# A change to a kernel

A Trainium2 kernel in raw Bass. Each change is traced through the code before it is run; then its result is given, and at the end why.

## The inputs

From the reference program:

~~~python
D_MODEL = 1024
BATCH = 1
SEQ = 256
DEPTH = 1
GRID_W = 64
HEAD_DIM = 64
NA_HEADS = 8
NA_WIN_H = 8
NA_WIN_W = 16
GQA_HEADS = 8
GQA_KV_HEADS = 2
Q_BLOCK = 128
ROPE_THETA = 10000.0
PEER_HEADS = 8
PEER_NKEYS = 128
PEER_EXPERTS = PEER_NKEYS * PEER_NKEYS
PEER_QDIM = 256
PEER_HALF = PEER_QDIM // 2
PEER_TOPK = 16
PEER_CHUNK = 128
EPS = 1e-6
NA_WIDTH = NA_HEADS * HEAD_DIM
GQA_Q_WIDTH = GQA_HEADS * HEAD_DIM
GQA_KV_WIDTH = GQA_KV_HEADS * HEAD_DIM
IN_SPLITS = (NA_WIDTH, NA_WIDTH, NA_WIDTH, GQA_Q_WIDTH, GQA_KV_WIDTH, GQA_KV_WIDTH, D_MODEL, D_MODEL)
IN_WIDTH = sum(IN_SPLITS)
IN_SPLIT_POINTS = tuple(int(p) for p in np.cumsum(IN_SPLITS)[:-1])
GDN_HEADS = 4
GDN_DK = 128
GDN_DV = 128
HG_HEADS = 4
HG_DK = 128
HG_DV = 128
GDN_QK = GDN_HEADS * GDN_DK
GDN_V = GDN_HEADS * GDN_DV
HG_K = HG_HEADS * HG_DK
HG_V = HG_HEADS * HG_DV
D_MIX = GDN_V + HG_V
D_IN = 2 * GDN_QK + 2 * GDN_V + 2 * GDN_HEADS + 2 * HG_K + 2 * HG_V
CONV_K = 4
CHUNK = 64
N_EXPERTS = 64
def setup_inputs(seed=0):
    out = dict(first_inputs(seed))
    for name, value in second_inputs(seed + 1).items():
        if name != "x":
            out[name + "_2"] = value
    return out
def setup_inputs(seed=0):
    import zlib
    import numpy as np
    out = dict(_drawn_inputs(seed))
    spreads = {}
    factors = {'norm1_w_2': 3.744,
     'gdn_norm_w_2': 34.458,
     'hg_lb_2': 8.0,
     'hg_norm_w_2': 28.356,
     'final_norm_w_2': 8.798,
     'norm2_w_2': 8.0,
     'router_bias_2': 7.302}
    for name, (base, spread) in spreads.items():
        noise = np.random.default_rng([zlib.crc32(name.encode()), seed]).standard_normal(out[name].shape)
        drawn = base * np.exp(spread * noise) if base else spread * noise
        out[name] = jnp.asarray(drawn.astype(out[name].dtype))
    for name, factor in factors.items():
        out[name] = (out[name] * factor).astype(out[name].dtype)
    return out
~~~

## The kernel

This version passes the check below. Parts that the changes do not touch are left out, as marked.

~~~python
from contextlib import ExitStack
import numpy as np
import concourse.bass as bass
from concourse import mybir
F32 = mybir.dt.float32
F32R = mybir.dt.float32r
U32 = mybir.dt.uint32
I32 = mybir.dt.int32
BF16 = mybir.dt.bfloat16
ALU = mybir.AluOpType
ACT = mybir.ActivationFunctionType
AX = mybir.AxisListType.X
P = 128
# ... lines 14 to 19 left out
CONSTS = [("ident", 128), ("ones", 128), ("triu", 128), ("level", 7 * 128), ("sel", 4 * 128), ("cos", 128),
          ("sin", 128), ("iota", 128), ("eps", 1), ("one", 1), ("strict", 128), ("tok", 2), ("tok8", 2)]
VECS = [("c", 8), ("conv", 48), ("lb", 8), ("w8", 64), ("alog", 4), ("dt", 4)]
ROWS = [("n1", 1024), ("n2", 1024), ("qn", 64), ("kn", 64), ("nf", 1024), ("n1b", 1024), ("gdn", 128), ("hg", 512), ("n2b", 1024),
        ("rb", 64), ("fin", 1024)]
def offsets(spec):
    at, out = 0, {}
    for name, n in spec:
        out[name] = (at, n)
        at += n
    return out, at
# ... lines 31 to 37 stand in the diff
             "folded": ("best", 4), "lists back": ("mod back", 16), "vt": ("qp", 8),
             "shared act": ("c act", 1), "h mm": ("scores", 32), "v turned": ("weights turned", 32),
             "gates turned": ("yk turned", 4), "kk": ("merge mm", 8), "g out": ("out mm", 4), "sums": ("key mm", 8),
             "logits": ("mod mm", 8), "lmk": ("max", 32), "lb": ("yk", 4),
             "x back": ("x kept", 16), "gates block 0": ("spilled 0", 128), "gates block 1": ("spilled 1", 128),
             "choices": ("rope turned", 3), "sig": ("w_in ev a", 10), "turned choices": ("mod", 8), "quad": ("yt", 4), "quad mm": ("values", 32),
             "quad ev": ("key scores", 8), "h qe": ("gated", 8), "updated": ("merged", 8),
             "entered": ("b_ada", 16), "d act": ("sl", 0), "d gated": ("hd", 0), "d down": ("yb", 0)}
class Sems:
    def __init__(self, nc, ctx):
        self.nc, self.ctx, self.made = nc, ctx, {}
    def base(self, name):
        return CONTINUES[name][1] if name in CONTINUES else 0
    def __call__(self, name):
        name = CONTINUES[name][0] if name in CONTINUES else name
# ... lines 53 to 55 left out
class Own:
    def __init__(self, eng, sems, name, count=()):
        self.e, self.sems, self.name, self.count, self.at = eng, sems, name, dict(count), None
    def step(self, inst, signal=None):
        signal = signal or self.name
        self.count[signal] = self.count.get(signal, 0) + 1
        inst.then_inc(self.sems(signal), 1)
        self.at = (signal, self.count[signal])
    def last(self):
        if self.at:
            self.wait_ge(*self.at)
    def wait_ge(self, signal, value):
        self.e.wait_ge(self.sems(signal), self.sems.base(signal) + value)
    def pass_fence(self):
        self.last()
        self.e.sem_inc(self.sems("fence"), 1)
    def fence(self, n, others):
        self.last()
        self.e.sem_inc(self.sems("fence"), 1)
        self.e.wait_ge(self.sems("fence"), n)
class Arena:
    def __init__(self, t, size):
        self.t, self.size, self.at = t, size, 0
# ... lines 79 to 90 left out
def program(nc, I, out):
    ctx = ExitStack()
    with ctx:
# ... lines 94 to 129 left out
        mem = Arena(big, SIZE)
# ... lines 131 to 134 left out
        SM = mem(192)
        base0 = mem.at
        assert base0 == MOD_AT
        MOD = mem(6144)
# ... lines 139 to 145 left out
        def row(name):
            a, n = RO[name]
            return I["rows"][0:1, a:a + n].to_broadcast([P, n])
        def bc(a, shape):
            return a.to_broadcast(shape)
        ident, ones, eps, iota = const("ident"), const("ones"), const("eps"), const("iota")
        TOK8 = const("tok8")
        strict, TOK, triu = const("strict"), const("tok"), const("triu")
        level = const("level").rearrange("p (k n) -> p k n", k=7)
        SC = SM[:, 0:2]
        units, at = [], {}
# ... lines 157 to 208 left out
        before = len(units)
# ... lines 210 to 235 left out
        def bank(b):
            return ps[:, b, :]
        def half_(t):
            return slice(t * 128, (t + 1) * 128)
# ... lines 240 to 249 left out
        def scaled_V(V, call, t, dst, src, gain, signal=None):
# ... lines 251 to 264 left out
        def turn_A(A, call, pairs):
            for t in range(2):
                for q in range(2):
                    A.wait_ge("turned", 4 * call + 2 * t + q + 1)
                    A.step(A.e.activation(pairs[:, 0, 4 * q:4 * q + 4, half_(t)], tiles(2 * t + q, 4), ACT.Copy), "turn hi")
        def turn_whole_A(A, call, whole, pair=None):
            for t in range(2):
                for q in range(2):
                    A.wait_ge("turned", 4 * call + 2 * t + q + 1)
# ... lines 274 to 315 left out
        mem.at = base0
# ... lines 317 to 319 left out
        mem.at = base0
# ... lines 321 to 332 left out
        mem.at = mark2 + 4864
# ... lines 334 to 336 left out
        mem.at = mark2 + 7936
# ... lines 338 to 352 left out
        def first_A(A):
            A.e.dma_start(CST, I["consts"]).then_inc(s("const"), 16)
            A.e.dma_start(NR0, row("n1")).then_inc(s("row n"), 16)
# ... lines 356 to 363 left out
        def first_V(V):
# ... lines 365 to 367 left out
            V.wait_ge("row n", 16)
# ... lines 369 to 377 left out
        def w_in_T(T):
            for j in range(9):
                if j == 8:
                    T.wait_ge("w_in ev v", 1)
                linear_T(T, HTR0, WR0, "w_in", j, 4 <= j, 2 if j == 8 else j)
        def w_in_A(A):
            A.e.dma_start(BIAS, I["na_bias"]).then_inc(s("bias"), 16)
            A.e.dma_start(RW[:, 0:64], row("qn")).then_inc(s("row rope"), 16)
            A.e.dma_start(RW[:, 64:128], row("kn")).then_inc(s("row rope"), 16)
# ... lines 387 to 423 left out
        def squares_V(V, hs, signal=None):
# ... lines 425 to 428 left out
        def rope_V(V):
            V.wait_ge("rope root", 1)
            V.wait_ge("row rope", 32)
# ... lines 432 to 459 left out
            V.step(V.e.tensor_copy(R2[:, :, 11:12, :], R2[:, :, 8:9, :]), "rope")
# ... lines 461 to 466 left out
        def rope_A(A, n):
            A.wait_ge("rope turned", 2 * n + 1)
            A.step(A.e.activation(QT[:, :, n * 128:(n + 1) * 128], tiles(7, 4), ACT.Copy, scale=0.125),
                   "rope root")
        def rope_keys_V(V):
            V.wait_ge("rope turned", 2)
# ... lines 473 to 512 left out
        def mod_A(A, n):
            A.wait_ge("mod mm", n + 1)
# ... lines 515 to 520 left out
        mem.at = mark2
        YT = mem(2, 4, 256)
        YK = mem(512)
        SB = mem(2, 256)
# ... lines 525 to 534 left out
        def attend_T(T):
            T.wait_ge("w_in ev a", 2)
            T.wait_ge("w_in ev v", 2)
            for i in range(NW_ + 4):
                if i < NW_:
# ... lines 540 to 543 left out
                    else:
                        if i == 16:
                            T.wait_ge("rope root", 3)
                            T.wait_ge("rope", 2)
                        q = QT[lo:lo + 64, h // 2, t * 128:(t + 1) * 128]
                        k = KT[lo:lo + 64, 0 if h // 4 == h % 2 else 1, :]
                    if i >= 2:
                        T.wait_ge("exp", i - 1)
                    T.step(T.e.matmul(bank(i % 2)[:, 0:256], q, k, start=True, stop=True), "scores")
                if 2 <= i <= NW_ + 1:
                    j = i - 2
                    if j == 0:
                        T.wait_ge("w_in ev v", 6)
                    T.wait_ge("exp", j + 1)
# ... lines 558 to 563 left out
                if 3 <= i < NW_ + 3:
# ... lines 565 to 570 left out
                    if j == 8:
                        T.wait_ge("rope root", 3)
# ... lines 573 to 579 left out
                if i == 9:
                    T.wait_ge("rope", 1)
                    T.wait_ge("w_in ev v", 7)
                    rope_T(T, 0)
                if i == 10:
                    T.wait_ge("w_in ev a", 4)
                    rope_T(T, 2)
                    T.wait_ge("rope root", 2)
                    rope_T(T, 1)
                for n in SUMS_AT.get(i, ()):
                    if n >= 2:
                        T.wait_ge("mod", n - 1)
                    else:
                        T.wait_ge("mod part", 16)
                        T.wait_ge("w_in ev a", 9 + n)
# ... lines 595 to 601 left out
        def attend_A(A):
            A.wait_ge("rope ss", 1)
            A.step(A.e.activation(ss, ss, ACT.Sqrt, bias=eps, scale=1.0 / 64), "rope root")
            for i in range(NW_ + 3):
                if i < NW_:
                    kind, t, h = work[i]
                    src = SB[:, i % 2, :] if kind == 0 else bank(i % 2)[:, 0:256]
                    A.wait_ge("max", i + 1)
                    if i >= 4:
                        A.wait_ge("weights turned", i - 3)
                    A.step(A.e.activation(EB[:, i % 4, :], src, ACT.Exp, bias=MX[:, i:i + 1], accum_out=LS[:, i:i + 1]),
                           "exp")
                if 2 <= i <= NW_ + 1 and copied(i - 2)[0] == "et a":
                    j = i - 2
                    A.wait_ge("weights turned", j + 1)
# ... lines 617 to 627 left out
                if i == NW_:
                    A.wait_ge("w_in ev a", 10)
# ... lines 630 to 635 left out
            A.e.dma_start(modrow, MOD0[0:1, :]).then_inc(s("mod stored"), 16)
        def attend_V(V):
            V.wait_ge("bias", 16)
            turning = rope_V(V)
            for i in range(NW_ + 4):
                if i < NW_:
# ... lines 642 to 644 left out
                    if kind == 0:
                        if i >= 2:
                            V.wait_ge("exp", i - 1)
# ... lines 648 to 653 left out
                if 2 <= i <= NW_ + 1 and copied(i - 2)[0] == "et v":
                    j = i - 2
                    V.wait_ge("weights turned", j + 1)
# ... lines 657 to 667 left out
                if 3 <= i < NW_ + 3 and work[i - 3][2] == 7:
# ... lines 669 to 672 left out
                    V.wait_ge("exp", j + 1)
                    V.step(V.e.reciprocal(r, LS[:, j - 7:j + 1]))
                    V.wait_ge("values", j + 1)
                    if g:
                        V.wait_ge("yk turned", g)
# ... lines 678 to 681 left out
                if i >= 4 and work[i - 4][2] == 7:
                    kind, t, h = work[i - 4]
                    g = (i - 4) // 8
                    V.wait_ge("yk turned", g + 1)
                    V.step(V.e.tensor_copy(YT[:, kind, :, t * 128:(t + 1) * 128], tiles(6 + g % 2, 4)), "yt")
        SK = big[:, SK_AT:SK_AT + 2048].rearrange("p (a b) -> p a b", a=16)
        def merge_T(T):
            T.wait_ge("yt", 4)
            T.wait_ge("mod", 8)
# ... lines 691 to 728 left out
        def merge_A(A):
            A.step(A.e.activation(SM[:, 180:181], eps, ACT.Sqrt))
            A.wait_ge("yt", 4)
            A.e.dma_start(NR1, row("n2")).then_inc(s("row n2"), 16)
# ... lines 733 to 736 left out
        mem.at = base
# ... lines 738 to 740 left out
        mem.at = base0
# ... lines 742 to 751 left out
        mem.at = base0 + (NA - SHIFT) * 256 - 9984
# ... lines 753 to 858 left out
        def keys_V(V):
            V.wait_ge("row n2", 16)
# ... lines 861 to 903 left out
        def gates_V(V, g):
# ... lines 905 to 907 left out
            V.wait_ge("best exp", g + 1)
# ... lines 909 to 915 left out
        def quad_V(V, n):
            b = quad_buffer(n)
            V.wait_ge("turned choices", n // 32 + 1)
# ... lines 919 to 926 left out
        mem.at = base
# ... lines 928 to 932 left out
        mem.at = SIZE - 2048
# ... lines 934 to 948 left out
        def peer_T(T):
            T.wait_ge("key scores", 8)
            for q, (kind, i) in enumerate(seq):
# ... lines 952 to 978 left out
                if kind == "u" and i < NA:
                    for n in QUADS_OF[i]:
                        T.wait_ge("quad", n + 1)
                        if n >= 2:
                            T.wait_ge("quad ev", n - 1)
# ... lines 984 to 989 left out
        def peer_A(A):
            for q, (kind, i) in enumerate(seq):
# ... lines 992 to 999 left out
                if kind == "u":
# ... lines 1001 to 1016 left out
                    for n in QUADS_OF[i] if i < NA else ():
                        r = n // 4
                        A.wait_ge("quad mm", n + 1)
                        if n == 0:
                            A.wait_ge("x kept", 16)
# ... lines 1022 to 1025 left out
                if q == seq_at[("v", 100)]:
                    A.wait_ge("hid lo", 92)
                    A.e.dma_start(RW2[:, 0, :], row("nf")).then_inc(s("row nf"), 16)
                    A.e.dma_start(RW2[:, 1, :], row("n1b")).then_inc(s("row nf"), 16)
# ... lines 1030 to 1034 left out
        def peer_V(V):
# ... lines 1036 to 1081 left out
            V.wait_ge("row nf", 32)
            V.wait_ge("mod back", 16)
# ... lines 1084 to 1092 left out
        def peer_G(G):
            G.wait_ge("xn", 4)
            G.wait_ge("fence", 12)
            G.e.dma_start(xkept, STAGE[0]).then_inc(s("x kept"), 16)
            for r in range(16):
                G.wait_ge("quad ev", 4 * r + 4)
# ... lines 1099 to 1101 left out
            for m in range(16):
# ... lines 1103 to 1107 left out
                if m == 9:
                    G.wait_ge("mod stored", 16)
                    G.wait_ge("hid lo", 60)
                    G.e.dma_start(MOD[:, 0:4096], bc(modrow, [P, 4096])).then_inc(s("mod back"), 16)
# ... lines 1112 to 1133 left out
        mem.at = base
# ... lines 1135 to 1140 left out
        QKV = mem(12, 256)
# ... lines 1142 to 1144 left out
        MOD2 = mem(2048)
# ... lines 1146 to 1151 left out
        mem.at = SIZE - 2048
        BROW = mem(4, 256)
        GROW = mem(4, 256)
# ... lines 1155 to 1162 left out
        COL = SM[:, 152:168].rearrange("p (w t h) -> p w t h", w=2, t=2)
        QN, KN = QKV[:, 0:4, :], QKV[:, 4:8, :]
        w8 = vec("w8").rearrange("p (k n) -> p k n", k=8)
        raw8 = ps[:, 0, 0:16].rearrange("p (t n) -> p t n", t=2)
        def heads(a):
            return a.rearrange("p (h n) -> p h n", h=4)
        def w_in2_freed(j):
            return ("w_in2 ev a", j + 1) if j < 10 else ("w_in2 ev v", j - 9) if j < 12 else ("w_in2 ev a", j - 1)
        def w_in2_T(T):
            for j in range(16):
# ... lines 1173 to 1175 left out
                if j == 0:
                    T.wait_ge("turn whole", 4)
                    for t in range(2):
                        for k in range(8):
                            inst = T.e.matmul(raw8[:, t, :], HT2[:, k, half_(t)], w8[:, k, :], start=k == 0, stop=k == 7)
                    T.step(inst, "w8 mm")
                if j in (3, 5):
                    c0 = 2 * (j - 3)
                    T.wait_ge("squares", j - 1)
                    for c in range(4):
                        for t in range(2):
                            o = 32 + 2 * (c0 + c) + t
                            inst = T.e.matmul(bank(0)[:, o:o + 1], SQ[:, c, half_(t)], ones[:, 0:1], start=True, stop=True)
                    T.step(inst, "sums")
                if j == 6:
                    T.wait_ge("decays", 1)
                    T.wait_ge("roots", 1)
                    for t in range(2):
                        inst = T.e.matmul(bank(0)[:, 16 + 4 * t:20 + 4 * t], triu, GLOG[:, t, :], start=True, stop=True)
                    T.step(inst, "sums")
                if 6 <= j < 10:
                    for n in (2 * j - 12, 2 * j - 11):
                        T.wait_ge("diagonal", n + 1)
                        if n >= 3:
# ... lines 1200 to 1211 stand in the diff
            A.e.dma_start(RWG[:, 0:128], row("gdn")).then_inc(s("row gdn"), 16)
            A.e.dma_start(RWG[:, 128:640], row("hg")).then_inc(s("row gdn"), 16)
            A.wait_ge("lb diff", 1)
            A.step(A.e.activation(LBT, LBT, ACT.Exp), "lb exp")
            A.step(A.e.activation(EA, vec("alog"), ACT.Exp))
            turn_whole_A(A, 2, HT2, 2)
            for j in range(16):
                if 2 <= j + 1 < 16:
                    split_A(A, WR0, "w_in2", j + 1)
                if j in (10, 11):
# ... lines 1222 to 1227 stand in the diff
                    if j == 1:
                        A.wait_ge("decay raw", 1)
                        A.step(A.e.activation(BETA, raw8[:, :, 0:4], ACT.Exp, scale=-1.0))
                        A.step(A.e.activation(GEXP, GLOG, ACT.Abs))
                        A.last()
                        A.step(A.e.activation(GEXP, GEXP, ACT.Exp, scale=-1.0))
                        A.last()
                        A.step(A.e.activation(GEXP, GEXP, ACT.Ln, bias=const("one")), "decay log")
                    for c in (2 * j, 2 * j + 1):
                        A.wait_ge("conv", c + 1)
                        A.step(A.e.activation(QKV[:, c, :], CV[:, c % 2, :], ACT.Silu), "conv act")
                    if j < 4:
# ... lines 1240 to 1242 left out
                        A.step(A.e.activation(SQ[:, 2 * (j % 2):2 * (j % 2) + 2, :], QKV[:, 2 * j:2 * j + 2, :], ACT.Square),
# ... lines 1244 to 1247 left out
                elif j < 8:
                    A.step(A.e.activation(GA[:, :, c4], p, ACT.Silu), "w_in2 ev a")
                elif j < 10:
                    cs = slice(2 * (j - 8), 2 * (j - 8) + 2)
                    A.step(A.e.activation(LF[:, cs, :], p, ACT.Sigmoid))
                    A.step(A.e.activation(KB[:, cs, :], p, ACT.Sigmoid, scale=-1.0), "w_in2 ev a")
                elif j < 14:
                    A.step(A.e.activation(QB[:, 2 * (j - 12):2 * (j - 12) + 2, :], p, ACT.Silu), "w_in2 ev a")
                else:
                    A.step(A.e.activation(GB[:, :, c4], p, ACT.Silu), "w_in2 ev a")
                if j in (6, 7):
                    for n in (2 * j - 12, 2 * j - 11):
                        A.wait_ge("spread", n + 1)
                        dst = (BROW, GROW)[n // 2]
                        A.step(A.e.activation(dst[:, :, half_(n % 2)], heads(bank(1 + n % 3)), ACT.Copy), "spread ev")
                if j == 9:
                    A.wait_ge("lb", 1)
                    A.last()
# ... lines 1266 to 1274 stand in the diff
            lb = vec("lb")
            cw = vec("conv").rearrange("p (c k) -> p c k", k=4)
            def diagonal(n, values, gain):
                if n >= 2:
                    V.wait_ge("spread", n - 1)
                V.step(V.e.tensor_tensor(DIAG[:, n % 2, :, :], bc(gain.unsqueeze(1), [P, 4, 128]),
                                         bc(values, [P, 4, 128]), ALU.mult), "diagonal")
            def scaled(n):
                w, t = (n - 4) // 2, n % 2
                o = QKV[:, 4 * w:4 * w + 4, half_(t)]
                V.wait_ge("spread", n + 1)
                V.step(V.e.tensor_tensor(o, o, heads(bank(1 + n % 3)), ALU.mult), "lengths")
            V.step(V.e.memset(MOD2, 0.0), "mod 2 zero")
            V.step(V.e.memset(RAW[:, :, 0:3], 0.0))
            V.step(V.e.tensor_tensor(LM, lb[:, 0:4], lb[:, 4:8], ALU.max))
            V.last()
            V.step(V.e.tensor_tensor(LBT[:, 0:4], lb[:, 0:4], LM, ALU.subtract))
            V.step(V.e.tensor_tensor(LBT[:, 4:8], lb[:, 4:8], LM, ALU.subtract), "lb diff")
            V.wait_ge("lb exp", 1)
# ... lines 1294 to 1299 left out
            V.step(V.e.tensor_scalar(OML, LBV, -1.0, 1.0, ALU.mult, ALU.add), "lb")
            for j in range(16):
                if 2 <= j + 1 < 16:
                    split_V(V, WR0, "w_in2", j + 1)
                if j < 6:
                    V.wait_ge("w_in2 ev a", j + 1)
                    for c in (2 * j, 2 * j + 1):
                        y = CV[:, c % 2, :]
                        if c >= 2:
                            V.wait_ge("conv act", c - 1)
# ... lines 1310 to 1319 left out
                if j == 4:
                    V.wait_ge("decay log", 1)
# ... lines 1322 to 1342 left out
                if j in (7, 8):
                    for n in (2 * j - 10, 2 * j - 9):
                        diagonal(n, ROOTS.rearrange("p (w h t) -> p w t h", w=2, t=2)[:, (n - 4) // 2, n % 2, :].unsqueeze(2),
                                 ident)
# ... lines 1347 to 1352 left out
                if 10 <= j < 12:
                    V.wait_ge("lin mm", LIN["w_in2"] + j + 1)
                    V.step(V.e.tensor_copy(IB[:, :, (j % 2) * 256:(j % 2 + 1) * 256], tiles(4 + j % 4)), "w_in2 ev v")
                if 12 <= j < 14:
                    V.wait_ge("forget", 4)
                    for c in (2 * j - 24, 2 * j - 23):
                        V.step(V.e.tensor_scalar(KB[:, c, :], KB[:, c, :], OML[:, c:c + 1], None, ALU.mult))
                        for t in range(2):
                            V.step(V.e.tensor_tensor_scan(LF[:, c, half_(t)], ones, LF[:, c, half_(t)], 0.0, ALU.mult,
                                                          ALU.add))
                if 6 <= j < 14:
# ... lines 1364 to 1369 stand in the diff
        OB = mx(2, 512)
        H_AT = mx(2, 4, 128)
        H_D = mx(2, 4, 256)
        QE = mx(2, 4, 256)
        KE = mx(2, 4, 256)
# ... lines 1375 to 1379 left out
        def head(h):
            return slice(h * 128, (h + 1) * 128)
        def forget_T(T):
            for t in range(2):
                for h in range(4):
                    inst = T.e.matmul(bank(6 + t)[:, head(h)], KB[:, h, half_(t)], QB[:, h, half_(t)], start=True,
# ... lines 1386 to 1401 left out
            T.wait_ge("h kb", 1)
            T.wait_ge("h at", 16)
            for h in range(4):
                inst = T.e.transpose(bank(6)[:, head(h)], H_EB[:, h, 0:128], ident)
            T.step(inst, "h tail")
            yield
            T.wait_ge("h kt", 1)
            for h in range(4):
                inst = T.e.matmul(bank(7)[:, head(h)], H_KT[:, head(h)], IB[:, 0, head(h)], start=True, stop=True)
            T.step(inst, "h tail")
            yield
            T.wait_ge("h ss", 1)
            for t in range(2):
                for h in range(4):
                    inst = T.e.matmul(bank(6 + t)[:, head(h)], H_AT[:, t, h, :], IB[:, t, head(h)], start=True,
                                      stop=t == 0)
                    if t:
                        inst = T.e.matmul(bank(6 + t)[:, head(h)], H_EB[:, h, 128:256], H_SS[:, head(h)], start=False,
                                          stop=True)
# ... lines 1421 to 1433 stand in the diff
                dv = H_D[:, k % 2, :, :].rearrange("p h n -> p (h n)").rearrange("p (b w) -> p b w", w=2 * m)
                ref = bv[:, :, m - 1:m]
                if k >= 2:
# ... lines 1437 to 1448 stand in the diff
                    V.last()
                    V.step(V.e.copy_predicated(H_AT[:, t, :, :],
                                               bc(level[:, k, :].bitcast(U32).unsqueeze(1), [P, 4, 128]),
                                               heads(bank(6 + t))), "h at")
            V.step(V.e.tensor_tensor(H_EB[:, :, 0:128], bc(LF[:, :, 127:128], [P, 4, 128]), LF[:, :, 0:128],
                                     ALU.subtract), "h eb")
            V.wait_ge("h eb exp", 1)
            V.step(V.e.tensor_tensor(H_EB[:, :, 128:256], H_EB[:, :, 128:256], QB[:, :, 128:256], ALU.mult))
            yield
            V.wait_ge("h eb exp", 2)
            V.step(V.e.tensor_tensor(H_EB[:, :, 0:128], H_EB[:, :, 0:128], KB[:, :, 0:128], ALU.mult), "h kb")
            yield
            V.wait_ge("h tail", 1)
            V.step(V.e.tensor_copy(H_KT, bank(6)), "h kt")
            yield
            V.wait_ge("h tail", 2)
# ... lines 1465 to 1471 left out
            V.wait_ge("h root", 1)
            V.step(V.e.reciprocal(s2, s2))
            V.last()
            for t in range(2):
# ... lines 1476 to 1487 stand in the diff
            A.wait_ge("h eb", 1)
            A.step(A.e.activation(H_EB[:, :, 0:128], H_EB[:, :, 0:128], ACT.Exp), "h eb exp")
        def fold_G(G):
            G.wait_ge("row gdn", 32)
            G.wait_ge("w_in2 ev a", 14)
# ... lines 1493 to 1495 left out
        def forget_G(G, k):
            G.wait_ge("h exp", k + 1)
            if k >= 2:
                G.wait_ge("h mm", 2 * k)
            G.step(G.e.tensor_tensor(KE[:, k % 2, :, :], KB, H_D[:, k % 2, :, :], ALU.mult), "h ke")
        mem.at = mark3
        SS = mem(512)
        KBT = mem(4, 256)
# ... lines 1504 to 1551 stand in the diff
                    T.wait_ge("xx", 2 * k + t + 1)
                    if k == 0 and t == 0:
                        T.wait_ge("vt", 3)
# ... lines 1555 to 1564 stand in the diff
            T.wait_ge("updated", 26)
            for t in range(2):
                if t:
                    T.wait_ge("g ss", 1)
                    for h in range(4):
                        inst = T.e.matmul(bank(3)[:, head(h)], KPT[:, h, :], SS[:, head(h)], start=True, stop=True)
# ... lines 1571 to 1573 left out
                for h in range(4):
                    inst = T.e.matmul(bank(4 * t)[:, head(h)], RT[:, t, h, :], VT[:, t, head(h)], start=True, stop=True)
# ... lines 1576 to 1578 left out
                for h in range(4):
                    o = bank(1 + 4 * t)[:, head(h)]
                    inst = T.e.matmul(o, AT[:, t, h, :], XX[:, t, h, :], start=True, stop=t == 0)
                    if t:
                        inst = T.e.matmul(o, QDT[:, h, :], SS[:, head(h)], start=False, stop=True)
                T.step(inst, "g out")
                next(other, None)
                if t == 0:
                    T.wait_ge("g kt", 1)
# ... lines 1588 to 1603 left out
        def squares_of_V(V, t):
# ... lines 1605 to 1607 left out
            V.step(V.e.tensor_reduce(s4[:, t, :], heads(JKO), AX, ALU.add), "o squares")
        def normed_V(V, t):
            V.wait_ge("o root", t + 1)
            V.step(V.e.reciprocal(s4[:, t, :], s4[:, t, :]))
            V.last()
            V.step(V.e.tensor_tensor(heads(OA[:, t, :]), heads(OA[:, t, :]), bc(s4[:, t, :].unsqueeze(2), [P, 4, 128]),
                                     ALU.mult))
            V.last()
# ... lines 1616 to 1632 stand in the diff
                    A.step(A.e.activation(XX[:, t, :, :], heads(bank(t)), ACT.Copy), "xx")
                for _ in range(4):
                    next(other, None)
            for _ in other:
                pass
            for t in range(2):
                A.wait_ge("solved", t + 1)
                A.step(A.e.activation(XX[:, t, :, :], heads(bank(4 * t)), ACT.Copy), "xx")
# ... lines 1641 to 1645 left out
            A.pass_fence()
        def level_G(G, k):
            for t in range(2):
                G.wait_ge("lt", 2 if k else t + 1)
                if k >= 2:
                    G.wait_ge("x mm", 2 * k + t - 3)
                G.step(G.e.tensor_tensor(LMK[k % 2][:, t, :, :], LT[:, t, :, :],
                                         bc(level[:, k, :].unsqueeze(1), [P, 4, 128]), ALU.mult), "lmk")
# ... lines 1654 to 1692 stand in the diff
                next(other, None)
                next(other, None)
# ... lines 1695 to 1704 stand in the diff
                    next(other, None)
                    V.wait_ge("carried", 1)
                    V.step(V.e.tensor_tensor(VT[:, 1, :], VT[:, 1, :], bank(3), ALU.subtract), "v new")
                next(other, None)
                next(other, None)
# ... lines 1710 to 1721 left out
            V.pass_fence()
        mem.at = mark3
        MT = mem(2, 2, 256)
        def back_A(A):
            A.e.dma_start(RWM[:, 0:1024], row("n2b")).then_inc(s("row r"), 16)
            A.e.dma_start(RWM[:, 1024:1088], row("rb")).then_inc(s("row r"), 16)
# ... lines 1728 to 1733 left out
        def back_V(V):
            turn_V(V, 3, HTR1)
            for j in range(4):
# ... lines 1737 to 1744 left out
                if j == 0:
                    V.wait_ge("row r", 32)
# ... lines 1747 to 1760 left out
        mem.size = CUT
        mem.at = base
# ... lines 1763 to 1843 left out
        def router_V(V):
# ... lines 1845 to 1913 left out
            V.wait_ge("gates turned", 1)
# ... lines 1915 to 1951 left out
        mem.at = mem_ways
# ... lines 1953 to 1998 left out
        def slots_T(T):
            def pick(r):
                pair = r // 4
                T.wait_ge("one row", 4 * pair + 4)
# ... lines 2003 to 2075 left out
        def slots_A(A):
# ... lines 2077 to 2084 left out
            for i in range(65):
# ... lines 2086 to 2092 left out
                if i:
                    A.wait_ge("hidden turned", i)
# ... lines 2095 to 2128 left out
        def slots_V(V):
# ... lines 2130 to 2136 left out
            for i in range(65):
                if i < 64:
# ... lines 2139 to 2141 left out
                    if i >= 2:
                        V.wait_ge("hidden turned", i - 1)
# ... lines 2144 to 2197 left out
        mem.at = mem_ways
# ... lines 2199 to 2265 left out
        mem.at = mem_ways
# ... lines 2267 to 2269 left out
        def final_A(A):
            A.e.dma_start(RWF, row("fin")).then_inc(s("row fin"), 16)
# ... lines 2272 to 2276 left out
        def final_V(V):
# ... lines 2278 to 2282 left out
            V.wait_ge("row fin", 16)
# ... lines 2284 to 2366 left out
        def _(eng):
# ... lines 2368 to 2373 left out
            G.wait_ge("fence", 33)
# ... lines 2375 to 2469 left out
    arrays, I = {}, {}
# ... lines 2471 to 2473 left out
        I[name] = nc.dram_tensor(f"in_{name}", a.shape, _mybir.dt.from_np(a.dtype), kind="ExternalInput").ap()
# ... lines 2475 to 2478 left out
~~~

## The check

Each version is built for the chip and then run in the instruction-level simulator with its race detector on. The run must end, and the outputs must be finite and agree with the reference within bounds. A version can fail by a data race, a semaphore race, a deadlock, NaN or inf, wrong values, a read of memory that it has not written, or a refusal by the build. The simulator fills memory that was never written with NaN and refuses most reads of bytes that still belong to an earlier tile.

## Change 1, to the kernel above

~~~diff
--- before.py
+++ after.py
@@ -31,7 +31,8 @@
 CO, CN = offsets(CONSTS)
 VO, VN = offsets(VECS)
 RO, RN = offsets(ROWS)
-CONTINUES = {"row rope": ("row n", 16), "row n2": ("row n", 48), "row nf": ("row n", 64), "row gdn": ("row n", 96),
+CONTINUES = {"g kb": ("decay raw", 1), "at": ("lb diff", 1), "mod kept": ("decay log", 1),
+             "row rope": ("row n", 16), "row n2": ("row n", 48), "row nf": ("row n", 64), "row gdn": ("row n", 96),
              "row r": ("x", 16), "row fin": ("row n", 128), "subkeys": ("bias", 16),
              "router": ("bias", 32), "h exp": ("exp", 32), "xx": ("et a", 24), "lb exp": ("best exp", 4),
              "tl exp": ("best exp", 5), "dt exp": ("best exp", 6), "o root": ("rope root", 3), "h root": ("gates", 4), "h made": ("w_in ev v", 7),
@@ -1200,12 +1201,13 @@
                             T.wait_ge("spread ev" if n < 7 else "lengths", n - 2 if n < 7 else n - 6)
                         T.step(T.e.matmul(bank(1 + n % 3), ones, DIAG[:, n % 2, :, :].rearrange("p h n -> p (h n)"),
                                           start=True, stop=True), "spread")
-            T.wait_ge("mod part", 24)
-            T.wait_ge("lengths", 4)
-            for n in range(4):
-                T.step(T.e.matmul(bank(n), ones, MOD2[:, n * 512:(n + 1) * 512], start=True, stop=True), "mod tail")
-            T.fence(21, 3)
-            T.fence(24, 3)
+                if j == 14:
+                    T.wait_ge("mod part", 24)
+                    T.wait_ge("lengths", 4)
+                    for n in range(4):
+                        T.step(T.e.matmul(bank(n), ones, MOD2[:, n * 512:(n + 1) * 512], start=True, stop=True), "mod tail")
+            T.pass_fence()
+            T.pass_fence()
         def w_in2_A(A):
             A.wait_ge("mod 2 zero", 1)
             A.e.dma_start(MOD2[0:1, :], I["b_ada"][:, 4096:6144]).then_inc(s("b_ada 2"), 16)
@@ -1222,6 +1224,11 @@
                     continue
                 p = tiles(4 + j % 4)
                 c4 = slice((j % 2) * 256, (j % 2 + 1) * 256)
+                if j == 15:
+                    delta_ahead_A(A)
+                    for n in range(4):
+                        A.wait_ge("mod tail", n + 1)
+                        A.step(A.e.activation(MOD[:, 4096 + n * 512:4096 + (n + 1) * 512], bank(n), ACT.Copy), "mod kept")
                 A.wait_ge("lin mm", LIN["w_in2"] + j + 1)
                 if j < 6:
                     A.step(A.e.activation(RAW[:, 2 * j:2 * j + 2, 3:259], p, ACT.Copy), "w_in2 ev a")
@@ -1266,9 +1273,6 @@
                     for c in range(4):
                         A.step(A.e.activation(LF[:, c, :], LF[:, c, :], ACT.Ln, scale=OML[:, c:c + 1],
                                               bias=LBV[:, c:c + 1]), "forget")
-            for n in range(4):
-                A.wait_ge("mod tail", n + 1)
-                A.step(A.e.activation(MOD[:, 4096 + n * 512:4096 + (n + 1) * 512], bank(n), ACT.Copy))
             A.fence(21, 3)
             A.fence(24, 3)
         def w_in2_V(V):
@@ -1364,6 +1368,8 @@
                     if j == 6:
                         V.wait_ge("b_ada 2", 16)
                     ada_V(V, 16 + j - 6, MOD2)
+                if j >= 14:
+                    delta_ahead_V(V, j - 14)
             V.fence(21, 3)
             V.fence(24, 3)
         mx = Arena(mix, SCRATCH)
@@ -1421,13 +1427,8 @@
                 T.step(inst, "h out")
                 yield
         def forget_V(V):
-            for t in range(2):
-                V.wait_ge("h mm", t + 1)
-                V.step(V.e.tensor_tensor(H_AT[:, t, :, :], heads(bank(6 + t)), bc(ident.unsqueeze(1), [P, 4, 128]),
-                                         ALU.mult), "h at")
-                yield
             lf = LF.rearrange("p h n -> p (h n)")
-            for k in range(7):
+            def decays(k):
                 m = 1 << k
                 nb = 1024 // (2 * m)
                 bv = lf.rearrange("p (b w) -> p b w", w=2 * m)
@@ -1437,12 +1438,25 @@
                     V.wait_ge("h ke", k - 1)
                 V.step(V.e.tensor_tensor(dv[:, :, 0:m], bc(ref, [P, nb, m]), bv[:, :, 0:m], ALU.subtract))
                 V.step(V.e.tensor_tensor(dv[:, :, m:2 * m], bv[:, :, m:2 * m], bc(ref, [P, nb, m]), ALU.subtract), "h d")
-                yield
+            def queries(k):
                 V.wait_ge("h exp", k + 1)
                 if k >= 2:
                     V.wait_ge("h mm", 2 * k)
                 V.step(V.e.tensor_tensor(QE[:, k % 2, :, :], QB, H_D[:, k % 2, :, :], ALU.mult), "h qe")
+            for t in range(2):
+                decays(t)
+                V.wait_ge("h mm", t + 1)
+                V.step(V.e.tensor_tensor(H_AT[:, t, :, :], heads(bank(6 + t)), bc(ident.unsqueeze(1), [P, 4, 128]),
+                                         ALU.mult), "h at")
                 yield
+            queries(0)
+            for k in range(7):
+                if 1 <= k < 6:
+                    decays(k + 1)
+                yield
+                yield
+                if k < 6:
+                    queries(k + 1)
                 yield
                 for t in range(2):
                     V.wait_ge("h mm", 2 * k + t + 3)
@@ -1476,12 +1490,16 @@
                 V.step(V.e.scalar_tensor_tensor(out=GB[:, t, :], in0=OB[:, t, :], scalar=s2[:, t:t + 1], in1=GB[:, t, :],
                                                 op0=ALU.mult, op1=ALU.mult))
         def forget_A(A):
-            for t in range(2):
-                yield
-            for k in range(7):
+            def exponents(k):
                 Dk = H_D[:, k % 2, :, :]
                 A.wait_ge("h d", k + 1)
                 A.step(A.e.activation(Dk, Dk, ACT.Exp), "h exp")
+            for t in range(2):
+                exponents(t)
+                yield
+            for k in range(7):
+                if 1 <= k < 6:
+                    exponents(k + 1)
                 for _ in range(3):
                     yield
             A.step(A.e.activation(H_EB[:, :, 128:256], LF[:, :, 128:256], ACT.Exp), "h eb exp")
@@ -1504,48 +1522,80 @@
         EG = mem(4, 128)
         KPT = mem(4, 128)
         QDT = mem(4, 128)
+        KTOK = EG.rearrange("p h n -> p (h n)")
+        RT = mem(2, 4, 128)
         VT = mem(2, 512)
-        KTOK = EG.rearrange("p h n -> p (h n)")
+        LT = mem(2, 4, 128)
         DT = mem(2, 4, 128)
-        LT = mem(2, 4, 128)
         AT = mem(2, 4, 128)
         TT_ = DT
-        RT = mem(2, 4, 128)
         XX = KBT.rearrange("p h n -> p (h n)").rearrange("p (t h n) -> p t h n", t=2, h=4)
         LMK = [g.rearrange("p h n -> p (h n)").rearrange("p (t h n) -> p t h n", t=2, h=4) for g in (BROW, GROW)]
         OA = QKV[:, 8:12, :].rearrange("p c n -> p (c n)").rearrange("p (t n) -> p t n", t=2)
         TL = SM[:, 168:172]
         def kk_bank(t, i):
-            return (3, 4, 5, 0)[2 * t + i]
+            return (4, 3, 5, 6)[2 * t + i]
+        def delta_ahead_A(A):
+            A.last()
+            A.step(A.e.activation(EG, GROW[:, :, 128:256], ACT.Exp), "g eg")
+            A.wait_ge("tl", 1)
+            A.step(A.e.activation(TL, TL, ACT.Exp), "tl exp")
+            for t in range(2):
+                A.wait_ge("dt", t + 1)
+                A.step(A.e.activation(DT[:, t, :, :], DT[:, t, :, :], ACT.Exp), "dt exp")
+        def delta_ahead_V(V, n):
+            if n == 0:
+                V.wait_ge("spread ev", 4)
+                V.last()
+                V.step(V.e.tensor_tensor(TL, GROW[:, :, 127:128].rearrange("p a b -> p (a b)"), COL[:, 1, 0, :],
+                                         ALU.subtract), "tl")
+                V.step(V.e.tensor_tensor(KBT, KN, BROW, ALU.mult), "g kb")
+                for t in range(2):
+                    for h in range(4):
+                        V.step(V.e.tensor_scalar(DT[:, t, h, :], GROW[:, h, half_(t)], COL[:, 1, t, h:h + 1], 0.0,
+                                                 ALU.subtract, ALU.min), "dt" if h == 3 else None)
+            else:
+                V.wait_ge("g eg", 1)
+                V.wait_ge("g kb", 1)
+                V.step(V.e.tensor_tensor(KPT, KBT[:, :, 128:256], EG, ALU.mult))
+                V.step(V.e.tensor_tensor(QDT, QN[:, :, 128:256], EG, ALU.mult), "g kq")
+                for t in range(2):
+                    V.wait_ge("dt exp", t + 1)
+                    V.step(V.e.tensor_tensor(DT[:, t, :, :], DT[:, t, :, :], bc(triu.unsqueeze(1), [P, 4, 128]), ALU.mult))
         def delta_T(T):
             other = forget_T(T)
-            for q in range(3):
-                for h in range(4):
-                    src = QKV[:, 8 + h, q * 128:(q + 1) * 128] if q < 2 else KN[:, h, 0:128]
-                    inst = T.e.transpose(bank(q)[:, head(h)], src, ident)
-                T.step(inst, "v turned")
-            T.wait_ge("g kq", 1)
-            for t in range(2):
-                for i, rhs in enumerate((KBT, QN)):
-                    if t and i:
-                        T.wait_ge("vt", 1)
+            T.wait_ge("lengths", 4)
+            T.wait_ge("g kb", 1)
+            for i, rhs in enumerate((KBT, QN)):
+                for t in range(2):
+                    T.wait_ge("w_in2 ev a", 13 if i else 12)
                     for h in range(4):
                         inst = T.e.matmul(bank(kk_bank(t, i))[:, head(h)], KN[:, h, half_(t)], rhs[:, h, half_(t)],
                                           start=True, stop=True)
                     T.step(inst, "kk")
+                if i == 0:
+                    T.wait_ge("conv act", 12)
+                    T.wait_ge("mod kept", 4)
+                    for q in range(3):
+                        for h in range(4):
+                            src = QKV[:, 8 + h, q * 128:(q + 1) * 128] if q < 2 else KN[:, h, 0:128]
+                            inst = T.e.transpose(bank(q)[:, head(h)], src, ident)
+                        T.step(inst, "v turned")
             for k in range(7):
                 for t in range(2):
                     T.wait_ge("lmk", 2 * k + t + 1)
-                    if k == 0 and t == 0:
-                        T.wait_ge("lt", 2)
                     if k:
                         T.wait_ge("updated", 4 * k + 2 * t - 3)
                         T.wait_ge("xx", 2 * k + t - 1)
-                    elif t:
-                        T.wait_ge("vt", 2)
+                    else:
+                        T.wait_ge("vt", t + 1)
                     for h in range(4):
-                        inst = T.e.matmul(bank(t)[:, head(h)], LMK[k % 2][:, t, h, :], TT_[:, t, h, :], start=True, stop=True)
+                        inst = T.e.matmul(bank(t)[:, head(h)], LMK[k % 2][:, t, h, :], TT_[:, t, h, :] if k else ident,
+                                          start=True, stop=True)
                     T.step(inst, "x mm")
+                if k == 0:
+                    T.wait_ge("at", 2)
+                    T.wait_ge("w_in2 ev a", 14)
                 next(other, None)
                 next(other, None)
                 for t in range(2):
@@ -1555,10 +1605,10 @@
                     if k:
                         T.wait_ge("updated", 4 * k + 2 * t - 2)
                     for h in range(4):
+                        r = RT[:, t, h, :] if k else ident
                         if k < 6:
-                            T.e.matmul(bank(2 + 2 * t)[:, head(h)], RT[:, t, h, :], XX[:, t, h, :], start=True, stop=True)
-                        inst = T.e.matmul(bank(3 + 2 * t)[:, head(h)], XX[:, t, h, :], RT[:, t, h, :], start=True,
-                                          stop=True)
+                            T.e.matmul(bank(2 + 2 * t)[:, head(h)], r, XX[:, t, h, :], start=True, stop=True)
+                        inst = T.e.matmul(bank(3 + 2 * t)[:, head(h)], XX[:, t, h, :], r, start=True, stop=True)
                     T.step(inst, "sub mm")
                 next(other, None)
                 next(other, None)
@@ -1616,17 +1666,11 @@
             V.step(V.e.tensor_tensor(GA[:, t, :], GA[:, t, :], OA[:, t, :], ALU.mult), "xn")
         def delta_A(A):
             other = forget_A(A)
-            A.step(A.e.activation(EG, GROW[:, :, 128:256], ACT.Exp), "g eg")
             for q in range(3):
                 A.wait_ge("v turned", q + 1)
                 if q == 2:
                     A.wait_ge("g kq", 1)
                 A.step(A.e.activation(VT[:, q, :] if q < 2 else KTOK, bank(q), ACT.Copy), "vt")
-            A.wait_ge("tl", 1)
-            A.step(A.e.activation(TL, TL, ACT.Exp), "tl exp")
-            for t in range(2):
-                A.wait_ge("dt", t + 1)
-                A.step(A.e.activation(DT[:, t, :, :], DT[:, t, :, :], ACT.Exp), "dt exp")
             for k in range(7):
                 for t in range(2):
                     A.wait_ge("x mm", 2 * k + t + 1)
@@ -1654,39 +1698,19 @@
         def delta_G(G):
             level_G(G, 0)
             level_G(G, 1)
-            for k in range(7):
+            forget_G(G, 0)
+            for k in range(1, 7):
                 forget_G(G, k)
-                if k + 2 < 7:
-                    level_G(G, k + 2)
+                if k + 1 < 7:
+                    level_G(G, k + 1)
         def delta_V(V):
             other = forget_V(V)
-            V.step(V.e.tensor_tensor(KBT, KN, BROW, ALU.mult))
-            V.wait_ge("g eg", 1)
-            V.last()
-            V.step(V.e.tensor_tensor(KPT, KBT[:, :, 128:256], EG, ALU.mult))
-            V.step(V.e.tensor_tensor(QDT, QN[:, :, 128:256], EG, ALU.mult), "g kq")
-            V.wait_ge("vt", 2)
-            for t in range(2):
-                V.step(V.e.tensor_tensor(heads(VT[:, t, :]), heads(VT[:, t, :]),
-                                         bc(COL[:, 0, t, :].unsqueeze(2), [P, 4, 128]), ALU.mult))
-            V.step(V.e.tensor_tensor(TL, GROW[:, :, 127:128].rearrange("p a b -> p (a b)"), COL[:, 1, 0, :],
-                                     ALU.subtract), "tl")
-            V.wait_ge("tl exp", 1)
-            V.wait_ge("vt", 3)
-            V.step(V.e.tensor_tensor(heads(KTOK), heads(KTOK), bc(TL.unsqueeze(2), [P, 4, 128]), ALU.mult), "g kt")
-            for t in range(2):
-                for h in range(4):
-                    V.step(V.e.tensor_scalar(DT[:, t, h, :], GROW[:, h, half_(t)], COL[:, 1, t, h:h + 1], 0.0,
-                                             ALU.subtract, ALU.min), "dt" if h == 3 else None)
-                V.wait_ge("dt exp", t + 1)
-                V.step(V.e.tensor_tensor(DT[:, t, :, :], DT[:, t, :, :], bc(triu.unsqueeze(1), [P, 4, 128]), ALU.mult))
-                V.last()
-                for i, dst in enumerate((LT, AT)):
-                    V.wait_ge("kk", 2 * t + i + 1)
-                    V.step(V.e.tensor_tensor(dst[:, t, :, :], heads(bank(kk_bank(t, i))), DT[:, t, :, :], ALU.mult))
-                V.last()
-                V.step(V.e.tensor_copy(TT_[:, t, :, :], bc(ident.unsqueeze(1), [P, 4, 128])))
-                V.step(V.e.tensor_copy(RT[:, t, :, :], bc(ident.unsqueeze(1), [P, 4, 128])), "lt")
+            for name, first, dst in (("lt", 1, LT), ("at", 3, AT)):
+                for t in range(2):
+                    V.wait_ge("kk", first + t)
+                    V.last()
+                    V.step(V.e.tensor_tensor(dst[:, t, :, :], heads(bank(kk_bank(t, first // 3))), DT[:, t, :, :], ALU.mult),
+                           name)
             for k in range(7):
                 V.last()
                 next(other, None)
@@ -1695,10 +1719,18 @@
                 for t in range(2):
                     V.wait_ge("sub mm", 2 * k + t + 1)
                     if k < 6:
-                        V.step(V.e.tensor_tensor(TT_[:, t, :, :], TT_[:, t, :, :], heads(bank(2 + 2 * t)), ALU.subtract),
-                               "updated")
-                    V.step(V.e.tensor_tensor(RT[:, t, :, :], RT[:, t, :, :], heads(bank(3 + 2 * t)), ALU.subtract),
-                           "updated")
+                        V.step(V.e.tensor_tensor(TT_[:, t, :, :], TT_[:, t, :, :] if k else bc(ident.unsqueeze(1), [P, 4, 128]),
+                                                 heads(bank(2 + 2 * t)), ALU.subtract), "updated")
+                    V.step(V.e.tensor_tensor(RT[:, t, :, :], RT[:, t, :, :] if k else bc(ident.unsqueeze(1), [P, 4, 128]),
+                                             heads(bank(3 + 2 * t)), ALU.subtract), "updated")
+                if 1 <= k < 4:
+                    V.wait_ge("vt", k)
+                    if k == 3:
+                        V.wait_ge("tl exp", 1)
+                        V.step(V.e.tensor_tensor(heads(KTOK), heads(KTOK), bc(TL.unsqueeze(2), [P, 4, 128]), ALU.mult), "g kt")
+                    else:
+                        V.step(V.e.tensor_tensor(heads(VT[:, k - 1, :]), heads(VT[:, k - 1, :]),
+                                                 bc(COL[:, 0, k - 1, :].unsqueeze(2), [P, 4, 128]), ALU.mult))
                 next(other, None)
             for t in range(2):
                 if t:
~~~

### Trace

1. The diff in order.
   - CONTINUES: "g kb" follows "decay raw" from 1, "at" follows "lb diff" from 1, "mod kept" follows "decay log" from 1.
   - w_in2_T: "mod tail" (banks 0-3) moves to j == 14; two `T.fence` become two `T.pass_fence`.
   - w_in2_A: at j == 15 it runs `delta_ahead_A` and the MOD copies; the tail copies go; `A.fence(21, 3)` and `A.fence(24, 3)` stay.
   - w_in2_V: `delta_ahead_V` at j = 14, 15; both fences stay.
   - forget_V and forget_A: decays, exponents and queries run one level earlier.
   - Layout: RT, VT, LT, DT, AT reordered; kk_bank becomes (4, 3, 5, 6).
   - delta_T: kk with i = 0 precedes the turns; ident replaces TT_ and RT at k = 0.
   - delta_A, delta_G, delta_V: setup moved; VT and KTOK scaling moves to k = 1, 2, 3.

2. Do the continued names count right? A waits `"decay raw", 1` and `"lb diff", 1`; "decay log" is stepped once by A. `wait_ge` adds the base, so "g kb" 1 is value 2, "at" 2 is value 3 and "mod kept" 4 is value 5. "g kb" and "at" are V steps, "mod kept" is an A step. The signalling of "decay raw" is left out; the single wait of 1 agrees with one increment. "best exp" 4, 5, 6 keeps its order on A: lb exp, tl exp, dt exp. The counts hold.

3. Can the moved "mod tail" deadlock? T at j = 14 needs "mod part" 24, which V gives by j = 13 (16 + 8), and "lengths" 4, earlier still. V through j = 13 needs "forget" 4, from A at j = 9. No printed wait there asks for T past linear 14. A at j = 15 needs "tl" 1 and "dt" 2, from V's `delta_ahead_V` at j = 14, which itself needs only "spread ev" 4 and its own last step. V at j = 15 needs "g eg" and "dt exp" from A. No cycle appears.

4. Do the early delta matmuls meet a PSUM bank in use? Linear outputs use banks 4 + j%4: j = 12, 13, 14, 15 use 4, 5, 6, 7. A's "w_in2 ev a" counts are 11, 12, 13, 14, since V takes j = 10, 11. kk with i = 0 uses banks 4 and 5 behind count 12; i = 1 uses 3 and 6 behind count 13. Banks 0-3 hold mod tail, and `T.wait_ge("mod kept", 4)` precedes the turns and i = 1. forget_T's banks 6 and 7 sit behind "at" 2 and count 14. x mm at k = 0 writes bank t behind "vt" t+1. sub mm on bank 2 has "vt" 3, on bank 3 "at" 2, and on 4 and 5 the "lt" reads earlier on V. Each is closed.

5. Are operands ready? V's "g kb" follows the KB products and the scans of j = 12, 13 behind `V.last()`. T reads KN after "lengths" 4. EG is written after `A.last()` covers GROW. KPT and QDT wait for "g eg" and "g kb". DT is written by V, exponentiated by A behind "dt", then multiplied by triu behind "dt exp". The "kk" order is now (i, t), so `first + t` gives 1, 2 for LT and 3, 4 for AT; `first // 3` gives 0 and 1, the matching banks. BROW and GROW become LMK on G only after "lt", by which V has passed "g eg" and "dt exp".

6. Is k = 0 right without the identity copies? x mm has ident as moving operand, sub mm uses r = ident, and the updates subtract from the broadcast ident, so values equal the old ones. DT is overwritten as TT_ only after V's own LT and AT products. "updated" still ends at 6*4 + 2 = 26, later than the VT scaling at k = 1, 2. KTOK is scaled at k = 3 and signals "g kt" before T needs it.

7. Does the forget reordering overwrite H_D or QE? decays(2), in trip k = 1, waits "h ke" 1; queries(0) ran earlier on V. decays(6), in trip 5, waits "h ke" 5. queries(2) waits "h mm" 4, which is the end of level 0. G now makes level 2 after forget_G(1), needing "h exp" 2, which A gives on its second `next`. Level 6 needs "h exp" 6, given on A's fifteenth `next`, in trip 3. Yields stay at 2 and then 3 per level. No cycle.

8. Layout: DT moves past RT and LT, to about word 6144 beyond mark3 if the left-out lines add nothing. What w_in2 keeps there is in left-out lines, so overlap of KBT, EG, KPT, QDT and DT with live w_in2 scratch cannot be settled. RT, VT, LT and AT are written only behind the fences of A and V.

9. What do the fences count? Formerly T, A and V each added 1 and waited for 21, then each added 1 and waited for 24, so the value before is 18. `pass_fence` only does `self.last()` and `sem_inc`. T therefore adds two without waiting: 20. T ends its j = 15 matmuls ahead of A, which must still evacuate bank 7, so A's first increment can make 21 with V not arrived. A's wait for 21 can be met by {T1, T2, A1} or by {T1, A1, V1}; the same holds for V's. Nothing orders T's second increment after V's first.

10. Does that let data through? After the wait for 21 each engine only increments again and waits for 24, which needs all six increments. No access lies between, so data order survives. Still, the wait for 21 is met by different sets of increments, which is a semaphore race by the check's wording. Before the change T's second increment stood behind its own wait for 21, so the set was fixed.

11. Weighing: banks, counts, values and generator order close in the printed lines; the mark3 overlap stays open. The remaining defect is the fence at 21, with T's two free increments against waits that A and V kept. The Trainium skill does not say how strictly such a wait is judged. Since it is harmless to data, a pass stays quite possible; the likeliest failure is a semaphore race on "fence".

Verdict before the run: it fails with a semaphore race (chance of passing: 42 in 100).

### Result

The version failed with a semaphore race.

~~~text
SemaphoreRace: Activation (I-25567) increments semaphore 121:s_fence from 22 to 23 and is not ordered after DVE (I-20713)'s wait for it >= 21, which can be met by PE (I-9477) (incremented it to 20), PE (I-9479) (incremented it to 21) and also by PE (I-9477) (incremented it to 20) and this update: on hardware the wait may pass after either.
~~~

## Trying a fix

Step 9 found it: PE's two free increments make `s_fence` 20 and 21, passing DVE's wait for 21, while Activation's own increment, 22 to 23 in this run, is not ordered after that wait. A and V must wait only for 24, which counts all six; T keeps its freedom.

~~~diff
--- before.py
+++ after.py
@@ -1274,5 +1274,5 @@
                         A.step(A.e.activation(LF[:, c, :], LF[:, c, :], ACT.Ln, scale=OML[:, c:c + 1],
                                               bias=LBV[:, c:c + 1]), "forget")
-            A.fence(21, 3)
+            A.pass_fence()
             A.fence(24, 3)
         def w_in2_V(V):
@@ -1371,5 +1371,5 @@
                 if j >= 14:
                     delta_ahead_V(V, j - 14)
-            V.fence(21, 3)
+            V.pass_fence()
             V.fence(24, 3)
         mx = Arena(mix, SCRATCH)
~~~

From 18, two increments each by T, A and V give exactly 24, so neither remaining wait can pass without all six, and later fence totals stay the same. No access lay between the two fences. Left-out code might wait for 21, and the first fault may hide a data race in the moved delta work or its layout. The run got past the early DVE setup, which favours a pass. Chance of passing: 80 in 100.

The patched version passed the check.

The pass confirms that dropping the two waits for 21 ends the race while the count still reaches 24. No run tested either hunk alone. The patch cures the fault and gives up no overlap: T still signals without waiting, and the moved delta work stays. The printed code shows no other wait for 21 on "fence".

## Why change 1 failed

The rule, from the message and the check's ban on semaphore races: an increment that a wait for at least a count did not count, and that could meet it in place of one that it counted, must be ordered after that wait, or after the increments that it counted. Before the change `T.fence(21, 3)` kept T's second increment behind T's own wait for 21, so that count took one increment from each engine.

By the code only the checker objects: between the waits for 21 and 24 Activation and DVE, the two engines that kept them, run only `last()` and a semaphore increment, touching no data. No chip run is shown.

The trace in hindsight. The forecast was right. Step 9 decided it, with the start at 18 and the sets that can meet a wait for 21. Step 10 tied this to the check's wording and rightly saw that the wait for 24 protects the data. Its words that each engine waits for 24 hold only for Activation and DVE: after the change T waits for neither count.

Step 8 rested on left-out lines; the patched version keeps that layout, so its overlap doubt closes in the simulator. What the deadlock, bank and operand checks of steps 3 to 7 cover is likewise kept by the patched version, which passed. Step 11's doubt about how strictly such a wait is judged is settled by the message.

To carry over. When one engine's counted barrier wait is removed so that it adds several increments freely, check every wait left at an intermediate count: different sets of increments may now reach it. Such a wait is safe only where every increment that it does not count, and that could meet it in place of one that it counts, is ordered after it, or after the increments that it counts; a wait for the count that needs all of them leaves none of them uncounted.
